# A change to a kernel

A Trainium2 kernel in Tile. Each change is traced through the code before it is run; then its result is given, and at the end why.

## The inputs

From the reference program:

~~~python
D_MODEL = 1024
BATCH = 1
SEQ = 2048
DEPTH = 1
MLA_HEADS = 8
Q_LORA_RANK = 384
KV_LORA_RANK = 128
QK_NOPE_DIM = 64
QK_ROPE_DIM = 32
V_HEAD_DIM = 64
QK_HEAD_DIM = QK_NOPE_DIM + QK_ROPE_DIM
MLA_WIDTH = MLA_HEADS * V_HEAD_DIM
Q_BLOCK = 128
ROPE_THETA = 10000.0
SGU_GROUPS = 8
SGU_GROUP_DIM = 64
SGU_WIDTH = SGU_GROUPS * SGU_GROUP_DIM
CHUNK = 128
RMS_EPS = 1e-6
LN_EPS = 1e-5
DN_ALPHA = (2.0 * DEPTH) ** 0.25
DN_BETA = (8.0 * DEPTH) ** -0.25
IN_SPLITS = (Q_LORA_RANK, KV_LORA_RANK, QK_ROPE_DIM, MLA_WIDTH,
             SGU_WIDTH, SGU_WIDTH, SGU_WIDTH, D_MODEL, D_MODEL)
IN_WIDTH = sum(IN_SPLITS)
kernel_name = "hybrid_mla_sgu_gated_deepnorm"
_first_inputs = setup_inputs
_narrow_inputs = setup_inputs
~~~

The reference program's inputs, by name, type and shape:

~~~text
x: float32 [1, 2048, 1024]
positions: int32 [1, 2048]
w_in: float32 [1, 1024, 4640]
b_in: float32 [1, 4640]
g_q: float32 [1, 384]
w_uq: float32 [1, 384, 8, 96]
g_kv: float32 [1, 128]
w_ukv: float32 [1, 128, 8, 128]
w_oa: float32 [1, 512, 1024]
sgu_ln_g: float32 [1, 512]
sgu_ln_b: float32 [1, 512]
w_s: float32 [1, 8, 128, 128]
b_s: float32 [1, 8, 128]
w_ob: float32 [1, 512, 1024]
w_out: float32 [1, 1024, 1024]
ln_g: float32 [1, 1024]
ln_b: float32 [1, 1024]
~~~

## The kernel

This version passes the check below. Lines that stand in the diff are not repeated here, as marked.

~~~python
from contextlib import ExitStack
import numpy as np
import concourse.bass as bass
import concourse.tile as tile
from concourse import mybir
from concourse._compat import with_exitstack
F32 = mybir.dt.float32
F32R = mybir.dt.float32r
BF16 = mybir.dt.bfloat16
I32 = mybir.dt.int32
AF = mybir.ActivationFunctionType
ALU = mybir.AluOpType
AX = mybir.AxisListType
PSUM = bass.MemoryType.PSUM
DRAM = bass.MemoryType.DRAM
P = 128
S = 2048
D = 1024
KD = D // P
H = 8
QR, KVR = 384, 128
DN, DR, DV = 64, 32, 64
DH = DN + DR
LAT = QR + KVR + DR
W = 512
C = 512
NT = S // P
SCALE = DH ** -0.5
RMS_EPS = 1e-6
LN_EPS = 1e-5
ALPHA = 2.0 ** 0.25
NEG = -1.0e30
INV_FREQ = [float.fromhex(v) for v in (
    '0x1.0000000000000p+0', '0x1.1feb340000000p-1', '0x1.43d1360000000p-2',
    '0x1.6c310e0000000p-3', '0x1.99999a0000000p-4', '0x1.ccab860000000p-5',
    '0x1.030dc40000000p-5', '0x1.235a720000000p-6', '0x1.47ae140000000p-7',
    '0x1.7089380000000p-8', '0x1.9e7c6e0000000p-9', '0x1.d22a500000000p-10',
# ... lines 38 to 43 stand in the diff
                        wsT, bsT, w_ab, w_out, ln_g, ln_b, out):
    nc = tc.nc
    act, dve, pool, pe, sp = nc.scalar, nc.vector, nc.gpsimd, nc.tensor, nc.sync
    def split(src, hi, lo):
# ... lines 48 to 59 stand in the diff
    krd = dram.tile([2, DR, S], F32, name="krd")
    vd = dram.tile([H, P, NT, 2 * DV], F32, name="vd")
    otd = dram.tile([W, S], F32, name="otd")
    mxd = dram.tile([W, S], F32, name="mxd")
    gd = dram.tile([MT, P, S], F32, name="gd")
    rd = dram.tile([H, S], F32, name="rd")
    cp = ctx.enter_context(tc.tile_pool(name="cp", bufs=1))
    ident = cp.tile([P, P], F32, name="ident")
    dve.memset(ident, 0.0)
    pool.affine_select(out=ident, in_=ident, compare_op=ALU.not_equal, fill=1.0,
# ... lines 70 to 87 stand in the diff
    xs = xs_cm.__enter__()
    xT_v = xT.rearrange("(k p) s -> p k s", p=P)
    xt = {}
    def load_x(c):
        hi = xp.tile([P, KD, C], F32R, tag="xh", name=f"xh{c}")
        lo = xp.tile([P, KD, C], F32R, tag="xl", name=f"xl{c}")
        for k in range(0, KD, 2):
            st = xs.tile([P, 2, C], F32, tag="st", name="xst")
            sp.dma_start(st, xT_v[:, k:k + 2, c * C:(c + 1) * C])
            for j in range(2):
                split(st[:, j, :], hi[:, k + j, :], lo[:, k + j, :])
        xt[c] = (hi, lo)
# ... lines 100 to 109 stand in the diff
        lo0 = xp.tile([P, KD, C], F32R, tag="xl", name="xl0")
        for k in range(0, KD, 2):
# ... lines 112 to 118 stand in the diff
        xt[0] = (hi0, lo0)
        blat = wp.tile([P, LAT], F32, name="blat")
        sp.dma_start(blat, b_lat.partition_broadcast(P))
        cc = wp.tile([P, NT, 16], F32, name="cc")
        sn = wp.tile([P, NT, 16], F32, name="sn")
        ns = wp.tile([P, NT, 16], F32, name="ns")
        posi = wp.tile([P, NT], I32, name="posi")
        sp.dma_start(posi, pos)
        fr = wp.tile([P, 16], F32, name="fr")
# ... lines 128 to 142 stand in the diff
            dve.scalar_tensor_tensor(ra, rb, -cst, ra, op0=ALU.mult, op1=ALU.add)
        PI = 3.1415925
        dve.tensor_scalar(ra, ra, PI, -PI, op0=ALU.min, op1=ALU.max)
        act.activation(sn, ra, AF.Sin)
        dve.tensor_scalar(rb, ra, -1.0, None, op0=ALU.mult)
        dve.tensor_tensor(rb, rb, ra, op=ALU.min)
        dve.tensor_scalar(rb, rb, float(np.pi / 2), None, op0=ALU.add)
        act.activation(cc, rb, AF.Sin)
        dve.tensor_scalar(ns, sn, -1.0, None, op0=ALU.mult)
        wqh = wp.tile([P, 3, H * DH], F32R, name="wqh")
        wql = wp.tile([P, 3, H * DH], F32R, name="wql")
        wkh = wp.tile([P, 2 * W], F32R, name="wkh")
        wkl = wp.tile([P, 2 * W], F32R, name="wkl")
        gq = wp.tile([P, 3], F32, name="gq")
        gk = wp.tile([P, 1], F32, name="gk")
        sp.dma_start(gq, g_q)
        sp.dma_start(gk, g_kv)
        for t in range(3):
            st = xs.tile([P, 2, C], F32, tag="st", name="uqs")
            v = st.rearrange("p a b -> p (a b)")[:, :H * DH]
            sp.dma_start(v, w_uq[:, t, :])
            dve.tensor_scalar(v, v, gq[:, t:t + 1], SCALE, op0=ALU.mult, op1=ALU.mult)
            split(v, wqh[:, t, :], wql[:, t, :])
        st = xs.tile([P, 2, C], F32, tag="st", name="uks")
        v = st.rearrange("p a b -> p (a b)")
        sp.dma_start(v, w_ukv)
        dve.tensor_scalar(v, v, gk, None, op0=ALU.mult)
        split(v, wkh, wkl)
        def rope(dst, src, t0, n, heads, nm):
            def tb(tab):
                a = tab[:, t0:t0 + n, :]
                if heads > 1:
                    a = a.to_broadcast([P, heads, 16])
                return a
            m = n * heads
            s4 = src.rearrange("p m (a b) -> p m a b", a=2)
            d4 = dst.rearrange("p m (a b) -> p m a b", a=2)
            t = wk.tile([P, m, 2, 16], F32, tag=f"rt{m}", name=nm)
            for a in range(2):
# ... lines 182 to 249 stand in the diff
                for f in range(3):
                    mm3(ps[:, :256], (lh[:, f, tk], ll[:, f, tk]),
# ... lines 252 to 287 stand in the diff
        wp = ph.enter_context(tc.tile_pool(name="p2w", bufs=1))
        wk = ph.enter_context(tc.tile_pool(name="p2k", bufs=2))
        ps_a = ph.enter_context(tc.tile_pool(name="p2a", bufs=3, space=PSUM))
        ps_m = ph.enter_context(tc.tile_pool(name="p2m", bufs=2, space=PSUM))
        ps_t = ph.enter_context(tc.tile_pool(name="p2t", bufs=1, space=PSUM))
        wvh = wp.tile([P, KD, W], F32R, name="wvh")
        wvl = wp.tile([P, KD, W], F32R, name="wvl")
        for k in range(0, KD, 2):
            st = xs.tile([P, 2, W], F32, tag="st", name="wvs")
            sp.dma_start(st, w_v[:, k:k + 2, :])
            split(st, wvh[:, k:k + 2, :], wvl[:, k:k + 2, :])
        def bcast(src, nm):
            t = wp.tile([P, W], F32, name=nm)
            sp.dma_start(t, src.partition_broadcast(P))
            return t
        bv, sgg, sgb = bcast(b_v, "bv"), bcast(sg_g, "sgg"), bcast(sg_b, "sgb")
        bs = wp.tile([P, H], F32, name="bs")
        sp.dma_start(bs, bsT)
        wsh = wp.tile([P, H, P], F32R, name="wsh")
        wsl = wp.tile([P, H, P], F32R, name="wsl")
        st = xs.tile([P, 2, C], F32, tag="st", name="wsst")
        v = st.rearrange("p a (b d) -> p (a b) d", d=P)
        sp.dma_start(v, wsT)
        pool.affine_select(out=v, in_=v, compare_op=ALU.is_ge, fill=0.0, base=0,
                           pattern=[[0, H], [1, P]], channel_multiplier=-1)
        split(v, wsh, wsl)
        for c in (2, 3, 0, 1):
            if c == 0:
                load_x(0)
                load_x(1)
            xh, xl = xt[c]
            vh = wk.tile([P, 4, W], F32R, tag="vh", bufs=1, name="vh")
            vl = wk.tile([P, 4, W], F32R, tag="vl", bufs=1, name="vl")
            for t in range(4):
                tk = slice(t * P, (t + 1) * P)
                ps = ps_a.tile([P, W], F32, tag="a", name="psa")
                for k in range(KD):
                    mm3(ps, (xh[:, k, tk], xl[:, k, tk]), (wvh[:, k, :], wvl[:, k, :]),
                        k == 0, k == KD - 1)
                gv = wk.tile([P, W], F32, tag="gv", bufs=3, name="gv")
                dve.tensor_tensor(gv, ps, bv, op=ALU.add)
                act.activation(gv, gv, AF.Gelu_apprx_tanh)
                bst = wk.tile([P, 6], F32, tag="bst", name="bst")
                mv = wk.tile([P, 2], F32, tag="mv", name="mv")
                rs = wk.tile([P, 1], F32, tag="rs", name="rs")
                tm = wk.tile([P, 1], F32, tag="tm", name="tm")
                dve.bn_stats(bst, gv)
                dve.bn_aggr(mv, bst)
                rsqrt(rs, mv[:, 1:2], 1.0, LN_EPS, tm, half[:, :1])
                dve.tensor_scalar(gv, gv, mv[:, 0:1], rs, op0=ALU.subtract, op1=ALU.mult)
                dve.tensor_tensor(gv, gv, sgg, op=ALU.mult)
                dve.tensor_tensor(gv, gv, sgb, op=ALU.add)
                split(gv, vh[:, t, :], vl[:, t, :])
            um = wk.tile([P, 4, W], F32, tag="um", bufs=1, name="um")
            for g2 in range(4):
                pm = ps_m.tile([P, 2, 4, 64], F32, tag="m", name="psm")
                for e in range(2):
                    g = 2 * g2 + e
                    ds = slice(g * 64, (g + 1) * 64)
                    mm3(pm[:, e], (wsh[:, g, :], wsl[:, g, :]),
                        (vh[:, :, ds], vl[:, :, ds]), True, True)
# ... lines 349 to 355 stand in the diff
                    pe.transpose(pt[:, t * P:(t + 1) * P], um[:, t, m * P:(m + 1) * P], ident)
                mo = wk.tile([P, C], F32, tag="mo", name="mo")
                act.copy(mo, pt)
                sp.dma_start(mxd[m * P:(m + 1) * P, c * C:(c + 1) * C], mo)
# ... lines 360 to 366 stand in the diff
        ps_g = ph.enter_context(tc.tile_pool(name="p3G", bufs=2, space=PSUM))
        def gates():
            for cs2 in ((0, 1), (2, 3)):
# ... lines 370 to 376 stand in the diff
                    wl = fw.tile([P, KD, P], F32R, tag="fwl", name="fwl")
# ... lines 378 to 390 stand in the diff
            Vt = kp.tile([P, NT, 2 * DV], F32R, tag="V", name="V")
            for i, K in enumerate((Kh, Kl)):
                sp.dma_start(K[:DN, :].bitcast(F32), kd[h, i])
# ... lines 394 to 410 stand in the diff
                sts = []
                for i, (k0, n) in enumerate(tiles):
# ... lines 413 to 429 stand in the diff
                for i, (k0, n) in enumerate(tiles):
# ... lines 431 to 503 stand in the diff
        wol = wp.tile([P, KD, D], F32R, name="wol")
        lng = wp.tile([P, D], F32, name="lng")
        lnb = wp.tile([P, D], F32, name="lnb")
        def load_wout(k):
            st = wk.tile([P, 2, 4, P], F32, tag="wst", name="wost")
            v = st.rearrange("p a b c -> p (a b c)")
            sp.dma_start(v, w_out[:, k, :])
            split(v, woh[:, k, :], wol[:, k, :])
        for c in range(4):
            tok = slice(c * C, (c + 1) * C)
            yah = yp.tile([P, 4, C], F32R, tag="yah", name="yah")
            yal = yp.tile([P, 4, C], F32R, tag="yal", name="yal")
            ybh = yp.tile([P, 4, C], F32R, tag="ybh", name="ybh")
            ybl = yp.tile([P, 4, C], F32R, tag="ybl", name="ybl")
# ... lines 518 to 531 stand in the diff
                fs = slice(f * P, (f + 1) * P)
                o = wk.tile([P, C], F32, tag="o", name="o")
                z = wk.tile([P, C], F32, tag="z", name="z")
# ... lines 535 to 541 stand in the diff
                dve.tensor_tensor(o, o, z, op=ALU.mult)
                split(o, yah[:, f, :], yal[:, f, :])
            mh = yp.tile([P, KD, C], F32R, tag="mh", name="mh")
            ml = yp.tile([P, KD, C], F32R, tag="ml", name="ml")
            for m in range(8):
                st = wk.tile([P, 2, 4, P], F32, tag="wst", name="wabst")
                sp.dma_start(st, w_ab[m])
                wh = wk.tile([P, 2, 4, P], F32R, tag="wh", name="wabh")
                wl = wk.tile([P, 2, 4, P], F32R, tag="wl", name="wabl")
                split(st, wh, wl)
                ga = wk.tile([P, C], F32, tag="ga", name="ga")
# ... lines 553 to 568 stand in the diff
                    load_wout(m)
            if c == 0:
                sp.dma_start(lng, ln_g.partition_broadcast(P))
                sp.dma_start(lnb, ln_b.partition_broadcast(P))
            for t in range(4):
                tk = slice(t * P, (t + 1) * P)
                row = slice(c * C + t * P, c * C + (t + 1) * P)
                xr = wk.tile([P, D], F32, tag="xr", name="xr")
                sp.dma_start(xr, x[row, :])
                bst = wk.tile([P, 2, 6], F32, tag="bst", name="bst")
                for n in range(2):
                    ns_ = slice(n * 512, (n + 1) * 512)
                    po = ps_o.tile([P, 512], F32, tag="o", name="po4")
# ... lines 582 to 598 stand in the diff
    x = np.asarray(i["x"])[0]
    w = np.asarray(i["w_in"])[0]
    b = np.asarray(i["b_in"])[0]
    wk = w.reshape(KD, P, -1)
    za, u, v, zb, ga, gb = 544, 1056, 1568, 2080, 2592, 3616
    feat = [o + P * m for o, n in ((za, 4), (u, 4), (zb, 4), (ga, 8), (gb, 8)) for m in range(n)]
    a = {
        "xT": x.T, "x": x,
        "pos": np.asarray(i["positions"])[0].reshape(NT, P).T,
        "invf": np.array(INV_FREQ, dtype=np.float32),
        "w_lat": wk[:, :, :LAT].transpose(1, 0, 2),
        "b_lat": b[:LAT],
        "w_v": wk[:, :, v:v + W].transpose(1, 0, 2),
        "b_v": b[v:v + W],
        "w_feat": np.stack([wk[:, :, o:o + P].transpose(1, 0, 2) for o in feat]),
        "b_feat": np.stack([b[o:o + P] for o in feat], axis=1),
        "g_q": np.asarray(i["g_q"])[0].reshape(3, P).T,
        "g_kv": np.asarray(i["g_kv"])[0].reshape(P, 1),
        "sg_g": np.asarray(i["sgu_ln_g"])[0], "sg_b": np.asarray(i["sgu_ln_b"])[0],
        "wsT": np.asarray(i["w_s"])[0].transpose(2, 0, 1),
        "bsT": np.asarray(i["b_s"])[0].T,
        "w_out": np.asarray(i["w_out"])[0].reshape(KD, P, D).transpose(1, 0, 2),
        "ln_g": np.asarray(i["ln_g"])[0], "ln_b": np.asarray(i["ln_b"])[0],
    }
    uq = np.asarray(i["w_uq"])[0].reshape(3, P, H, DH).transpose(1, 0, 2, 3)
    a["w_uq"] = np.concatenate([uq[..., :DN].reshape(P, 3, H * DN), uq[..., DN:].reshape(P, 3, H * DR)], axis=2)
    uk = np.asarray(i["w_ukv"])[0]
    a["w_ukv"] = np.concatenate([uk[..., :DN].reshape(P, W), uk[..., DN:].reshape(P, W)], axis=1)
    ab = np.stack([np.asarray(i["w_oa"])[0], np.asarray(i["w_ob"])[0]]).reshape(2, 4, P, 8, P)
    a["w_ab"] = ab.transpose(3, 2, 0, 1, 4)
    return {k: c(v) for k, v in a.items()}
_INS = ["xT", "x", "pos", "invf", "w_lat", "b_lat", "w_v", "b_v", "w_feat", "b_feat",
        "g_q", "w_uq", "g_kv", "w_ukv", "sg_g", "sg_b", "wsT", "bsT", "w_ab", "w_out", "ln_g", "ln_b"]
def kernel(**inputs):
    import concourse.bacc as _bacc
    from concourse.bass_utils import run_bass_kernel_spmd as _run
    laid = _layout(inputs)
    nc = _bacc.Bacc("TRN2", target_bir_lowering=False, num_devices=1)
    arrays, args = {}, []
    for name in _INS:
        a = laid[name]
        arrays[f"in_{name}_dram"] = a
        args.append(nc.dram_tensor(f"in_{name}_dram", a.shape, mybir.dt.from_np(a.dtype), kind="ExternalInput").ap())
    args.append(nc.dram_tensor("out_0_dram", (S, D), F32, kind="ExternalOutput").ap())
    with tile.TileContext(nc) as tc:
        hybrid_layer_kernel(tc, *args)
    r = _run(nc, [arrays], core_ids=[0])
    return r.results[0]["out_0_dram"].reshape(1, S, D)
~~~

## The check

Each version is built for the chip and then run in the instruction-level simulator with its race detector on. The run must end, and the outputs must be finite and agree with the reference within bounds. A version can fail by a data race, a semaphore race, a deadlock, NaN or inf, wrong values, a read of memory that it has not written, or a refusal by the build. The simulator fills memory that was never written with NaN and refuses most reads of bytes that still belong to an earlier tile. Tile gives a tile its slot at its first write; tiles of one tag take their slots in the order in which the code first writes them, while other ready work may be reordered; a deadlock over slots is found when the kernel is built.

## Change 1, to the kernel above

~~~diff
--- before.py
+++ after.py
@@ -38,6 +38,8 @@
     '0x1.0624de0000000p-10', '0x1.26d42c0000000p-11', '0x1.4b96be0000000p-12',
     '0x1.74eea60000000p-13')]
 MT_ZA, MT_U, MT_ZB, MT_GA, MT_GB, MT = 0, 4, 8, 12, 20, 28
+MT_ORDER = [m for f in range(4) for m in (MT_U + f, MT_ZB + f, MT_ZA + f)] + list(range(MT_GA, MT))
+FILL = 1.3
 @with_exitstack
 def hybrid_layer_kernel(ctx, tc, xT, x, pos, invf, w_lat, b_lat, w_v, b_v,
                         w_feat, b_feat, g_q, w_uq, g_kv, w_ukv, sg_g, sg_b,
@@ -48,12 +50,18 @@
         act.copy(hi, src)
         dve.tensor_tensor(lo, src, hi.bitcast(F32), op=ALU.subtract)
     def mm3(ps, a, b, first, last):
-        pe.matmul(ps, a[0], b[0], start=first, stop=False)
-        pe.matmul(ps, a[0], b[1], start=False, stop=False)
-        pe.matmul(ps, a[1], b[0], start=False, stop=last)
+        mm(ps, a[0], b[0], start=first, stop=False)
+        mm(ps, a[0], b[1], start=False, stop=False)
+        mm(ps, a[1], b[0], start=False, stop=last)
     def rsqrt(dst, ssum, scale, eps, tmp, half):
         dve.tensor_scalar(tmp, ssum, scale, eps, op0=ALU.mult, op1=ALU.add)
         pool.tensor_tensor(dst, tmp, half, op=ALU.pow)
+    keep = [False]
+    def inorder(ins):
+        if keep[0]:
+            tc.keep_in_program_order(ins)
+    def mm(*args, **kw):
+        inorder(pe.matmul(*args, **kw))
     dram = ctx.enter_context(tc.tile_pool(name="dram", bufs=1, space=DRAM))
     qd = dram.tile([H, 2, DH, S], F32, name="qd")
     kd = dram.tile([H, 2, DN, S], F32, name="kd")
@@ -70,18 +78,16 @@
                        base=0, pattern=[[-1, P]], channel_multiplier=1)
     ident_b = cp.tile([P, P], BF16, name="ident_b")
     dve.tensor_copy(ident_b, ident)
-    maskf = cp.tile([P, P], F32, name="maskf")
-    dve.memset(maskf, 0.0)
-    pool.affine_select(out=maskf, in_=maskf, compare_op=ALU.is_ge, fill=NEG,
+    mask_b = cp.tile([P, P], BF16, name="mask_b")
+    dve.memset(mask_b, 0.0)
+    pool.affine_select(out=mask_b, in_=mask_b, compare_op=ALU.is_ge, fill=NEG,
                        base=0, pattern=[[-1, P]], channel_multiplier=1)
-    mask_b = cp.tile([P, P], BF16, name="mask_b")
-    dve.tensor_copy(mask_b, maskf)
-    half = cp.tile([P, 16], F32, name="half")
+    half = cp.tile([P, 2], F32, name="half")
     dve.memset(half, -0.5)
     bft = cp.tile([P, MT], F32, name="bft")
     sp.dma_start(bft, b_feat)
-    ls = cp.tile([P, H, NT, 4], F32, name="ls")
-    dve.memset(ls, 0.0)
+    bfh = cp.tile([P, MT], F32, name="bfh")
+    dve.tensor_scalar(bfh, bft, 0.5, None, op0=ALU.mult)
     xp_cm = tc.tile_pool(name="xp", bufs=2, side="right")
     xp = xp_cm.__enter__()
     xs_cm = tc.tile_pool(name="xs", bufs=3, side="right")
@@ -100,10 +106,10 @@
     with ExitStack() as ph:
         wp = ph.enter_context(tc.tile_pool(name="p1w", bufs=1))
         wk = ph.enter_context(tc.tile_pool(name="p1k", bufs=2))
-        ev = ph.enter_context(tc.tile_pool(name="p1e", bufs=3))
+        ev = ph.enter_context(tc.tile_pool(name="p1e", bufs=4))
         ps_l = ph.enter_context(tc.tile_pool(name="p1l", bufs=2, space=PSUM))
-        ps_t = ph.enter_context(tc.tile_pool(name="p1t", bufs=2, space=PSUM))
-        ps_u = ph.enter_context(tc.tile_pool(name="p1u", bufs=2, space=PSUM))
+        ps_t = ph.enter_context(tc.tile_pool(name="p1t", bufs=1, space=PSUM))
+        ps_u = ph.enter_context(tc.tile_pool(name="p1u", bufs=1, space=PSUM))
         wlh = wp.tile([P, KD, LAT], F32R, name="wlh")
         wll = wp.tile([P, KD, LAT], F32R, name="wll")
         hi0 = xp.tile([P, KD, C], F32R, tag="xh", name="xh0")
@@ -112,7 +118,7 @@
             st = xs.tile([P, 2, C], F32, tag="st", name="xst")
             sp.dma_start(st, xT_v[:, k:k + 2, 0:C])
             for j in range(2):
-                ws = wk.tile([P, LAT], F32, tag="lat", bufs=3, name="wst")
+                ws = wk.tile([P, LAT], F32, tag="lat", name="wst")
                 act.dma_start(ws, w_lat[:, k + j, :])
                 split(st[:, j, :], hi0[:, k + j, :], lo0[:, k + j, :])
                 split(ws, wlh[:, k + j, :], wll[:, k + j, :])
@@ -128,15 +134,14 @@
         sp.dma_start(fr, invf.partition_broadcast(P))
         posf = wp.tile([P, NT], F32, name="posf")
         dve.tensor_copy(posf, posi)
-        ra = wp.tile([P, NT, 16], F32, name="ra")
-        rb = wp.tile([P, NT, 16], F32, name="rb")
+        ra = wk.tile([P, NT, 16], F32, tag="qr", name="ra")
+        rb = wk.tile([P, NT, 16], F32, tag="qr", name="rb")
         dve.tensor_tensor(ra, posf.unsqueeze(2).to_broadcast([P, NT, 16]),
                           fr.unsqueeze(1).to_broadcast([P, NT, 16]), op=ALU.mult)
         MAGIC = 12582912.0
         dve.tensor_scalar(rb, ra, float(1.0 / (2.0 * np.pi)), MAGIC, op0=ALU.mult, op1=ALU.add)
         dve.tensor_scalar(rb, rb, -MAGIC, None, op0=ALU.add)
         C1 = 6.28125
-        C2 = float(np.float32(2.0 * np.pi - C1).view(np.uint32) & np.uint32(0xFFFFF000))
         C2 = float(np.uint32(np.float32(2.0 * np.pi - C1).view(np.uint32) & np.uint32(0xFFFFE000)).view(np.float32))
         C3 = float(np.float32(2.0 * np.pi - C1 - C2))
         for cst in (C1, C2, C3):
@@ -182,68 +187,57 @@
                 dve.tensor_tensor(d4[:, :, a, :], s4[:, :, a, :], tb(cc), op=ALU.mult)
                 dve.tensor_tensor(t[:, :, a, :], s4[:, :, 1 - a, :], tb(ns if a == 0 else sn), op=ALU.mult)
             dve.tensor_tensor(d4, d4, t, op=ALU.add)
-        lat_n = {}
-        krb = {}
-        def latent(c, t):
+        krs = {}
+        def latent(c, ts):
             xh, xl = xt[c]
-            tk = slice(t * P, (t + 1) * P)
-            lat = wk.tile([P, LAT], F32, tag="lat", bufs=3, name="lat")
-            for h2 in range(2):
+            pss = {}
+            for t in ts:
+                for h2 in range(2):
+                    pss[t, h2] = ps_l.tile([P, 272], F32, tag=f"l{h2}", name="psl")
+            order = ([(k, t, h2) for k in range(KD) for t in ts for h2 in range(2)] if len(ts) > 1
+                     else [(k, t, h2) for t in ts for h2 in range(2) for k in range(KD)])
+            for k, t, h2 in order:
+                tk = slice(t * P, (t + 1) * P)
                 cs = slice(h2 * 272, (h2 + 1) * 272)
-                ps = ps_l.tile([P, 272], F32, tag=f"l{h2}", name="psl")
-                for k in range(KD):
-                    mm3(ps, (xh[:, k, tk], xl[:, k, tk]),
-                        (wlh[:, k, cs], wll[:, k, cs]), k == 0, k == KD - 1)
-                dve.tensor_tensor(lat[:, cs], ps, blat[:, cs], op=ALU.add)
-            sq = wk.tile([P, QR], F32, tag="sq", name="sq")
-            ss = wk.tile([P, 2], F32, tag="ss", name="ss")
-            act.activation(sq, lat[:, :QR], AF.Square, scale=float(QR ** -0.5), accum_out=ss[:, 0:1])
-            act.activation(sq[:, :KVR], lat[:, QR:QR + KVR], AF.Square, scale=float(KVR ** -0.5), accum_out=ss[:, 1:2])
-            rs = wk.tile([P, 2], F32, tag="rs", name="rs")
-            rsqrt(rs, ss, 1.0, RMS_EPS, ss, half[:, :2])
-            cn = wk.tile([P, QR + KVR], F32, tag="cn", name="cn")
-            dve.tensor_scalar(cn[:, :QR], lat[:, :QR], rs[:, 0:1], None, op0=ALU.mult)
-            dve.tensor_scalar(cn[:, QR:], lat[:, QR:QR + KVR], rs[:, 1:2], None, op0=ALU.mult)
-            kr = wk.tile([P, 1, DR], F32, tag="kr", bufs=6, name="kr")
-            rope(kr, lat[:, QR + KVR:].unsqueeze(1), 4 * c + t, 1, 1, "krt")
-            lat_n[c, t] = (cn, kr)
-        def latent_T(c, t, lh, ll, psk):
-            cn, kr = lat_n.pop((c, t))
+                mm3(pss[t, h2], (xh[:, k, tk], xl[:, k, tk]),
+                    (wlh[:, k, cs], wll[:, k, cs]), k == 0, k == KD - 1)
+            res = []
+            for t in ts:
+                lat = wk.tile([P, LAT], F32, tag="lat", name="lat")
+                for h2 in range(2):
+                    cs = slice(h2 * 272, (h2 + 1) * 272)
+                    dve.tensor_tensor(lat[:, cs], pss[t, h2], blat[:, cs], op=ALU.add)
+                sq = wk.tile([P, QR], F32, tag="sq", bufs=1, name="sq")
+                ss = wk.tile([P, 2], F32, tag="ss", name="ss")
+                act.activation(sq, lat[:, :QR], AF.Square, scale=float(QR ** -0.5), accum_out=ss[:, 0:1])
+                act.activation(sq[:, :KVR], lat[:, QR:QR + KVR], AF.Square, scale=float(KVR ** -0.5),
+                               accum_out=ss[:, 1:2])
+                rs = wk.tile([P, 2], F32, tag="rs", name="rs")
+                rsqrt(rs, ss, 1.0, RMS_EPS, ss, half[:, :2])
+                cn = wk.tile([P, QR + KVR], F32, tag="cn", name="cn")
+                dve.tensor_scalar(cn[:, :QR], lat[:, :QR], rs[:, 0:1], None, op0=ALU.mult)
+                dve.tensor_scalar(cn[:, QR:], lat[:, QR:QR + KVR], rs[:, 1:2], None, op0=ALU.mult)
+                kr = wk.tile([P, 1, DR], F32, tag="kr", bufs=6, name="kr")
+                rope(kr, lat[:, QR + KVR:].unsqueeze(1), 4 * c + t, 1, 1, "krt")
+                krs[c, t] = kr
+                res.append(cn)
+            return res
+        def latent_T(t, cn, lh, ll):
             pt = ps_t.tile([P, 4, P], F32, tag="pt", name="pt")
             for f in range(4):
                 pe.transpose(pt[:, f, :], cn[:, f * P:(f + 1) * P], ident)
             tk = slice(t * P, (t + 1) * P)
             split(pt, lh[:, :, tk], ll[:, :, tk])
+        def evict(ps, rows, dst):
+            e = ev.tile([P, 2, C], F32R, tag="e", name="e")
+            split(ps, e[:rows, 0, :], e[:rows, 1, :])
+            n = rows // dst.shape[1]
+            for j in range(n):
+                r = slice(j * dst.shape[1], (j + 1) * dst.shape[1])
+                sp.dma_start(dst[j], e[r].bitcast(F32))
         def up(c, lh, ll):
-            t0 = c * C
-            tok = slice(t0, t0 + C)
-            def evict(ps, rows, dests, n=C):
-                hi = ev.tile([P, C], F32R, tag="eh", name="eh")
-                lo = ev.tile([P, C], F32R, tag="el", name="el")
-                split(ps, hi[:rows, :n], lo[:rows, :n])
-                for r0, r1, dst in dests:
-                    sp.dma_start(dst[0], hi[r0:r1, :n].bitcast(F32))
-                    sp.dma_start(dst[1], lo[r0:r1, :n].bitcast(F32))
-            pk = ps_t.tile([DR, C], F32, tag="pt", name="pk")
-            for t in range(4):
-                pe.transpose(pk[:, t * P:(t + 1) * P], krb[c, t][:, 0, :], ident)
-            evict(pk, DR, [(0, DR, (krd[0, :, tok], krd[1, :, tok]))])
-            for j in range(4):
-                ps = ps_u.tile([P, C], F32, tag="u", name="psk")
-                cs = slice(j * P, (j + 1) * P)
-                mm3(ps, (wkh[:, cs], wkl[:, cs]), (lh[:, 3, :], ll[:, 3, :]), True, True)
-                evict(ps, P, [(e * DN, (e + 1) * DN, (kd[2 * j + e, 0, :, tok], kd[2 * j + e, 1, :, tok]))
-                              for e in range(2)])
-            for t in range(4):
-                tk = slice(t * P, (t + 1) * P)
-                ps = ps_u.tile([P, C], F32, tag="u", name="psv")
-                mm3(ps, (lh[:, 3, tk], ll[:, 3, tk]), (wkh[:, W:], wkl[:, W:]), True, True)
-                vt = ev.tile([P, H, 2, DV], F32R, tag="vt", bufs=2, name="vt")
-                p3 = ps.rearrange("p (h d) -> p h d", h=H)
-                split(p3, vt[:, :, 0, :], vt[:, :, 1, :])
-                sp.dma_start(vd[:, :, 4 * c + t, :].rearrange("h p d -> p h d"),
-                             vt.rearrange("p h a d -> p h (a d)").bitcast(F32))
-            prs = [ps_t.tile([P, C], F32, tag="pt", name="pr") for _ in range(2)]
+            tok = slice(c * C, (c + 1) * C)
+            prs = [ps_t.tile([P, C], F32, tag="pr", name="pr") for _ in range(2)]
             for t in range(4):
                 tk = slice(t * P, (t + 1) * P)
                 ps = ps_u.tile([P, C], F32, tag="u", name="psr")
@@ -252,36 +246,48 @@
                         (wqh[:, f, W:], wql[:, f, W:]), f == 0, f == 2)
                 qr = wk.tile([P, H, DR], F32, tag="qr", name="qr")
                 rope(qr, ps[:, :256].rearrange("p (h d) -> p h d", h=H), 4 * c + t, 1, H, "qrt")
+                ps = ps_u.tile([P, C], F32, tag="u", name="psk")
+                cs = slice(t * P, (t + 1) * P)
+                mm3(ps, (wkh[:, cs], wkl[:, cs]), (lh[:, 3, :], ll[:, 3, :]), True, True)
+                evict(ps, P, kd[2 * t:2 * t + 2, :, :, tok].rearrange("e i r s -> e r i s"))
+                ps = ps_u.tile([P, C], F32, tag="u", name="psv")
+                mm3(ps, (lh[:, 3, tk], ll[:, 3, tk]), (wkh[:, W:], wkl[:, W:]), True, True)
+                e = ev.tile([P, 2, C], F32R, tag="e", name="ve")
+                vt = e.rearrange("p a b -> p (a b)").rearrange("p (h i d) -> p h i d", h=H, i=2)
+                split(ps.rearrange("p (h d) -> p h d", h=H), vt[:, :, 0, :], vt[:, :, 1, :])
+                sp.dma_start(vd[:, :, 4 * c + t, :].rearrange("h p d -> p h d"),
+                             vt.rearrange("p h i d -> p h (i d)").bitcast(F32))
                 q2 = qr.rearrange("p h d -> p (h d)")
                 for e in range(2):
                     pe.transpose(prs[e][:, tk], q2[:, e * P:(e + 1) * P], ident)
-            for e in range(2):
-                evict(prs[e], P, [(j * DR, (j + 1) * DR,
-                                   (qd[4 * e + j, 0, DN:, tok], qd[4 * e + j, 1, DN:, tok]))
-                                  for j in range(4)])
-            for j in range(4):
                 ps = ps_u.tile([P, C], F32, tag="u", name="psq")
-                cs = slice(j * P, (j + 1) * P)
                 for f in range(3):
                     mm3(ps, (wqh[:, f, cs], wql[:, f, cs]), (lh[:, f, :], ll[:, f, :]), f == 0, f == 2)
-                evict(ps, P, [(e * DN, (e + 1) * DN, (qd[2 * j + e, 0, :DN, tok], qd[2 * j + e, 1, :DN, tok]))
-                              for e in range(2)])
-        pend = None
+                evict(ps, P, qd[2 * t:2 * t + 2, :, :DN, tok].rearrange("e i r s -> e r i s"))
+                if t < 3:
+                    yield
+            for e in range(2):
+                evict(prs[e], P, qd[4 * e:4 * e + 4, :, DN:, tok].rearrange("e i r s -> e r i s"))
+            pk = ps_t.tile([DR, C], F32, tag="pt", name="pk")
+            for t in range(4):
+                pe.transpose(pk[:, t * P:(t + 1) * P], krs[c, t][:, 0, :], ident)
+            evict(pk, DR, krd.unsqueeze(0)[:, :, :, tok].rearrange("e i r s -> e r i s"))
+            yield
+        pend = iter(())
         for c in range(4):
             if c > 0:
                 load_x(c)
-            lh = wk.tile([P, 4, C], F32R, tag="lh", bufs=1, name="lh")
-            ll = wk.tile([P, 4, C], F32R, tag="ll", bufs=1, name="ll")
-            for t in range(4):
-                latent(c, t)
-                krb[c, t] = lat_n[c, t][1]
-                if t > 0:
-                    latent_T(c, t - 1, lh, ll, None)
-                if t == 0 and pend is not None:
-                    up(*pend)
-            latent_T(c, 3, lh, ll, None)
-            pend = (c, lh, ll)
-        up(*pend)
+            lh = wk.tile([P, 4, C], F32R, tag="lh", name="lh")
+            ll = wk.tile([P, 4, C], F32R, tag="ll", name="ll")
+            for ts in ([(0, 1), (2,), (3,)] if c == 0 else [(0,), (1,), (2,), (3,)]):
+                cns = latent(c, ts)
+                for t in ts:
+                    next(pend, None)
+                for t, cn in zip(ts, cns):
+                    latent_T(t, cn, lh, ll)
+            pend = up(c, lh, ll)
+        for _ in pend:
+            pass
     fw_cm = tc.tile_pool(name="fw", bufs=2, side="right")
     fw = fw_cm.__enter__()
     with ExitStack() as ph:
@@ -349,7 +355,8 @@
                 for e in range(2):
                     g = 2 * g2 + e
                     ds = slice(g * 64, (g + 1) * 64)
-                    dve.tensor_scalar(um[:, :, ds], pm[:, e], bs[:, g:g + 1], None, op0=ALU.add)
+                    dve.tensor_scalar(um[:, :, ds], pm[:, e], bs[:, g:g + 1], 0.25,
+                                      op0=ALU.add, op1=ALU.mult)
             for m in range(4):
                 pt = ps_t.tile([P, C], F32, tag="t", name="ptu")
                 for t in range(4):
@@ -360,7 +367,7 @@
     with ExitStack() as ph:
         kp = ph.enter_context(tc.tile_pool(name="p3k", bufs=2))
         pp = ph.enter_context(tc.tile_pool(name="p3p", bufs=4))
-        sm = ph.enter_context(tc.tile_pool(name="p3s", bufs=4))
+        sm = ph.enter_context(tc.tile_pool(name="p3s", bufs=2))
         ps_s = ph.enter_context(tc.tile_pool(name="p3S", bufs=4, space=PSUM))
         ps_t = ph.enter_context(tc.tile_pool(name="p3T", bufs=1, space=PSUM))
         ps_o = ph.enter_context(tc.tile_pool(name="p3O", bufs=1, space=PSUM))
@@ -370,7 +377,8 @@
                 if cs2[0]:
                     load_x(2)
                     load_x(3)
-                for m in range(MT):
+                gu = {}
+                for m in MT_ORDER:
                     st = xs.tile([P, KD, P], F32, tag="st", name="fst")
                     sp.dma_start(st, w_feat[m])
                     wh = fw.tile([P, KD, P], F32R, tag="fwh", name="fwh")
@@ -378,13 +386,36 @@
                     split(st, wh, wl)
                     for c in cs2:
                         xh, xl = xt[c]
+                        tok = slice(c * C, (c + 1) * C)
                         ps = ps_g.tile([P, C], F32, tag="g", name="psg")
                         for k in range(KD):
                             mm3(ps, (wh[:, k, :], wl[:, k, :]), (xh[:, k, :], xl[:, k, :]),
                                 k == 0, k == KD - 1)
+                            if k < KD - 1:
+                                yield
                         o = fw.tile([P, C], F32, tag="fo", name="fo")
+                        if m >= MT_GA:
+                            act.activation(o, ps, AF.Tanh, scale=0.5, bias=bfh[:, m:m + 1])
+                            sp.dma_start(gd[m, :, tok], o)
+                            yield
+                            continue
                         dve.tensor_scalar(o, ps, bft[:, m:m + 1], None, op0=ALU.add)
-                        sp.dma_start(gd[m, :, c * C:(c + 1) * C], o)
+                        t = fw.tile([P, C], F32, tag="ft", name="ft")
+                        if MT_U <= m < MT_ZB:
+                            act.activation(t, o, AF.Square)
+                            dve.tensor_scalar(t, t, 0.044715, 1.0, op0=ALU.mult, op1=ALU.add)
+                            dve.tensor_tensor(t, t, o, op=ALU.mult)
+                            act.activation(t, t, AF.Tanh, scale=float(np.sqrt(2.0 / np.pi)))
+                            g = fw.tile([P, C], F32, tag="gu", bufs=3, name="gu")
+                            dve.scalar_tensor_tensor(g, t, 1.0, o, op0=ALU.add, op1=ALU.mult)
+                            gu[m - MT_U, c] = g
+                        else:
+                            act.activation(t, o, AF.Tanh, scale=0.5)
+                            dve.scalar_tensor_tensor(o, t, 1.0, o, op0=ALU.add, op1=ALU.mult)
+                            if m >= MT_ZB:
+                                dve.tensor_tensor(o, o, gu.pop((m - MT_ZB, c)), op=ALU.mult)
+                            sp.dma_start(gd[m, :, tok], o)
+                        yield
         def head(h):
             Kh = kp.tile([DH, S], F32R, tag="Kh", name="Kh")
             Kl = kp.tile([DH, S], F32R, tag="Kl", name="Kl")
@@ -394,17 +425,16 @@
                 sp.dma_start(K[DN:, :].bitcast(F32), krd[i])
             sp.dma_start(Vt.bitcast(F32), vd[h])
             return Kh, Kl, Vt
+        probs = {}
         def scores(h, hd, qc):
             Kh, Kl, Vt = hd
-            Qh = kp.tile([DH, 256], F32R, tag="Qh", name="Qh")
-            Ql = kp.tile([DH, 256], F32R, tag="Ql", name="Ql")
-            for i, Q in enumerate((Qh, Ql)):
-                sp.dma_start(Q.bitcast(F32), qd[h, i, :, qc * 256:(qc + 1) * 256])
-            res = []
+            Qt = kp.tile([DH, 2, 256], F32R, tag="Q", name="Q")
+            sp.dma_start(Qt.bitcast(F32), qd[h, :, :, qc * 256:(qc + 1) * 256].rearrange("i r s -> r i s"))
+            res = probs[h, qc] = []
             for j in range(2):
                 b = 2 * qc + j
                 L = (b + 1) * P
-                qs = slice(j * P, (j + 1) * P)
+                Qh, Ql = (Qt[:, i, j * P:(j + 1) * P] for i in range(2))
                 tiles = [(k0, min(512, L - k0)) for k0 in range(0, L, 512)]
                 mx = sm.tile([P, 4], F32, tag="mx", name="mx")
                 nm = sm.tile([P, 1], F32, tag="nm", name="nm")
@@ -413,17 +443,18 @@
                     ps = ps_s.tile([P, 512], F32, tag="s", name="pss")
                     last = i == len(tiles) - 1
                     ks = slice(k0, k0 + n)
-                    pe.matmul(ps[:, :n], Qh[:, qs], Kh[:, ks], start=True, stop=False)
-                    pe.matmul(ps[:, :n], Qh[:, qs], Kl[:, ks], start=False, stop=False)
-                    pe.matmul(ps[:, :n], Ql[:, qs], Kh[:, ks], start=False, stop=not last)
+                    mm(ps[:, :n], Qh, Kh[:, ks], start=True, stop=False)
+                    mm(ps[:, :n], Qh, Kl[:, ks], start=False, stop=False)
+                    mm(ps[:, :n], Ql, Kh[:, ks], start=False, stop=not last)
                     if last:
-                        pe.matmul(ps[:, n - P:n], ident_b, mask_b, start=False, stop=True)
+                        mm(ps[:, n - P:n], ident_b, mask_b, start=False, stop=True)
                     if len(tiles) == 1:
                         dve.tensor_reduce(nm, ps[:, :n], axis=AX.X, op=ALU.max, negate=True)
                     else:
                         dve.tensor_reduce(mx[:, i:i + 1], ps[:, :n], axis=AX.X, op=ALU.max)
                     sts.append(ps)
-                    yield
+                    if not last:
+                        yield 3 * n / 2.4
                 if len(tiles) > 1:
                     dve.tensor_reduce(nm, mx[:, :len(tiles)], axis=AX.X, op=ALU.max, negate=True)
                 pr = pp.tile([P, S], F32, tag="p", name="pr")
@@ -431,73 +462,96 @@
                     act.activation(pr[:, k0:k0 + n], sts[i][:, :n], AF.Exp, bias=nm,
                                    accum_out=ls[:, h, b, i:i + 1])
                 res.append(pr)
-            probs[h, qc] = res
-        probs = {}
+                yield 3 * n / 2.4
         def weighted(h, hd, qc):
             Vt = hd[2]
             pr = probs.pop((h, qc))
             po = ps_o.tile([P, 256], F32, tag="o", name="po")
             nk = 2 * (qc + 1)
+            def pv(k, ph_, pl_):
+                for i in range(2):
+                    q0 = P if (k == nk - 2 and i == 1) else 0
+                    mm(po[:, q0:], Vt[:, k + i, :], ph_[:, i, q0:], start=k + i == 0, stop=False)
+                    mm(po[:, q0:], Vt[:, k + i, :], pl_[:, i, q0:], start=False, stop=k + i == nk - 1)
+            pend = None
             for k in range(0, nk, 2):
+                if pend:
+                    pv(*pend)
                 pt = ps_t.tile([P, 2, 256], F32, tag="t", name="pt")
-                ph_ = pp.tile([P, 2, 256], F32R, tag="ph", bufs=3, name="ph")
-                pl_ = pp.tile([P, 2, 256], F32R, tag="pl", bufs=3, name="pl")
+                ph_ = pp.tile([P, 2, 256], F32R, tag="ph", bufs=2, name="ph")
+                pl_ = pp.tile([P, 2, 256], F32R, tag="pl", bufs=2, name="pl")
                 last = k == nk - 2
                 for i in range(2):
                     for j in range(2):
                         if last and i == 1 and j == 0:
                             continue
-                        pe.transpose(pt[:, i, j * P:(j + 1) * P], pr[j][:, (k + i) * P:(k + i + 1) * P], ident)
+                        inorder(pe.transpose(pt[:, i, j * P:(j + 1) * P],
+                                             pr[j][:, (k + i) * P:(k + i + 1) * P], ident))
                 if last:
                     split(pt[:, 0, :], ph_[:, 0, :], pl_[:, 0, :])
                     split(pt[:, 1, P:], ph_[:, 1, P:], pl_[:, 1, P:])
                 else:
                     split(pt, ph_, pl_)
-                for i in range(2):
-                    q0 = P if (last and i == 1) else 0
-                    pe.matmul(po[:, q0:], Vt[:, k + i, :], ph_[:, i, q0:], start=k + i == 0, stop=False)
-                    pe.matmul(po[:, q0:], Vt[:, k + i, :], pl_[:, i, q0:], start=False, stop=k + i == nk - 1)
-                yield
+                pend = (k, ph_, pl_)
+                yield 8 * 109.0
+            pv(*pend)
             o1 = sm.tile([DV, 256], F32, tag="o1", name="o1")
             o2 = sm.tile([DV, 256], F32, tag="o2", name="o2")
             act.copy(o1, po[DV:, :])
             dve.tensor_tensor(o2, po[:DV, :], o1, op=ALU.add)
             sp.dma_start(otd[h * DV:(h + 1) * DV, qc * 256:(qc + 1) * 256], o2)
+            yield 1.0
         def attention():
+            order = [(h, qc if h % 2 == 0 else 7 - qc) for h in range(H) for qc in range(8)]
+            hds = {0: head(0)}
             prev = None
-            hds = {0: head(0)}
-            order = [(h, qc) for h in range(H) for qc in range(8)]
-            for h, qc in order:
-                if qc == 0 and h + 1 < H:
+            for n, (h, qc) in enumerate(order + [(None, None)]):
+                if h is not None and n % 8 == 1 and h + 1 < H:
                     hds[h + 1] = head(h + 1)
-                a = scores(h, hds[h], qc)
-                b = weighted(*prev) if prev else iter(())
-                while True:
-                    da = next(a, 1)
-                    db = next(b, 1)
-                    if da and db:
-                        break
-                    yield
-                prev = (h, hds[h], qc)
-            for _ in weighted(*prev):
-                yield
-        for _ in attention():
-            pass
+                a = scores(h, hds[h], qc) if h is not None else iter(())
+                b = weighted(prev[0], hds[prev[0]], prev[1]) if prev else iter(())
+                na = sum((2 * qc + j) // 4 + 1 for j in range(2)) if h is not None else 1
+                nb = prev[1] + 2 if prev else 1
+                ia = ib = 0
+                while ia < na or ib < nb:
+                    if ib >= nb or (ia < na and ia * nb <= ib * na):
+                        ia += 1
+                        cost = next(a, None)
+                    else:
+                        ib += 1
+                        cost = next(b, None)
+                    if cost is not None:
+                        yield cost
+                assert next(a, None) is None and next(b, None) is None
+                prev = (h, qc)
+        ls = sm.tile([P, H, NT, 4], F32, tag="ls", bufs=1, name="ls")
+        dve.memset(ls, 0.0)
+        fill = gates()
+        keep[0] = True
+        credit = 0.0
+        for cost in attention():
+            credit += cost * FILL
+            while credit > 0.0:
+                credit -= 650.0
+                next(fill, None)
         l1 = sm.tile([P, H * NT], F32, tag="l1", bufs=1, name="l1")
         dve.tensor_reduce(l1, ls.rearrange("p h b i -> p (h b) i"), axis=AX.X, op=ALU.add)
+        dve.tensor_scalar(l1, l1, 2.0, None, op0=ALU.mult)
         pl1 = ps_t.tile([P, P], F32, tag="t", name="pl1")
         pe.transpose(pl1, l1, ident)
         r1 = sm.tile([P, P], F32, tag="r1", bufs=1, name="r1")
         dve.reciprocal(r1, pl1)
         sp.dma_start(rd.rearrange("h (b q) -> (h b) q", q=P), r1)
-        gates()
+        left = sum(1 for _ in fill)
+        keep[0] = False
+        print("steps of gates left:", left)
     fw_cm.__exit__(None, None, None)
     xs_cm.__exit__(None, None, None)
     xp_cm.__exit__(None, None, None)
     with ExitStack() as ph:
+        yp = ph.enter_context(tc.tile_pool(name="p4y", bufs=1))
+        wk = ph.enter_context(tc.tile_pool(name="p4k", bufs=2))
         wp = ph.enter_context(tc.tile_pool(name="p4w", bufs=1))
-        wk = ph.enter_context(tc.tile_pool(name="p4k", bufs=2))
-        yp = ph.enter_context(tc.tile_pool(name="p4y", bufs=1))
         ps_a = ph.enter_context(tc.tile_pool(name="p4a", bufs=2, space=PSUM))
         ps_o = ph.enter_context(tc.tile_pool(name="p4o", bufs=3, space=PSUM))
         woh = wp.tile([P, KD, D], F32R, name="woh")
@@ -518,14 +572,9 @@
             for f in range(4):
                 fs = slice(f * P, (f + 1) * P)
                 y = wk.tile([P, C], F32, tag="y", name="y")
-                u = wk.tile([P, C], F32, tag="o", name="u")
                 z = wk.tile([P, C], F32, tag="z", name="zb")
                 sp.dma_start(y, mxd[fs, tok])
-                sp.dma_start(u, gd[MT_U + f, :, tok])
                 sp.dma_start(z, gd[MT_ZB + f, :, tok])
-                act.activation(u, u, AF.Gelu_apprx_tanh)
-                act.activation(z, z, AF.Silu)
-                dve.tensor_tensor(y, y, u, op=ALU.mult)
                 dve.tensor_tensor(y, y, z, op=ALU.mult)
                 split(y, ybh[:, f, :], ybl[:, f, :])
             for f in range(4):
@@ -535,7 +584,6 @@
                 r = wk.tile([P, C], F32, tag="r", name="r")
                 sp.dma_start(o, otd[fs, tok])
                 sp.dma_start(z, gd[MT_ZA + f, :, tok])
-                act.activation(z, z, AF.Silu)
                 for e in range(2):
                     sp.dma_start(r[e * DV:(e + 1) * DV, :], rd[2 * f + e, tok].partition_broadcast(DV))
                 dve.tensor_tensor(o, o, r, op=ALU.mult)
@@ -553,16 +601,14 @@
                 gb = wk.tile([P, C], F32, tag="gb", name="gb")
                 sp.dma_start(ga, gd[MT_GA + m, :, tok])
                 sp.dma_start(gb, gd[MT_GB + m, :, tok])
-                act.activation(ga, ga, AF.Sigmoid)
-                act.activation(gb, gb, AF.Sigmoid)
                 pb = ps_a.tile([P, C], F32, tag="b", name="pb")
                 pa = ps_a.tile([P, C], F32, tag="a", name="pa")
                 for f in range(4):
                     mm3(pb, (wh[:, 1, f, :], wl[:, 1, f, :]), (ybh[:, f, :], ybl[:, f, :]), f == 0, f == 3)
                 for f in range(4):
                     mm3(pa, (wh[:, 0, f, :], wl[:, 0, f, :]), (yah[:, f, :], yal[:, f, :]), f == 0, f == 3)
-                dve.tensor_tensor(gb, gb, pb, op=ALU.mult)
-                dve.tensor_tensor(ga, ga, pa, op=ALU.mult)
+                dve.scalar_tensor_tensor(gb, gb, 1.0, pb, op0=ALU.add, op1=ALU.mult)
+                dve.scalar_tensor_tensor(ga, ga, 1.0, pa, op0=ALU.add, op1=ALU.mult)
                 dve.tensor_tensor(ga, ga, gb, op=ALU.add)
                 split(ga, mh[:, m, :], ml[:, m, :])
                 if c == 0:
@@ -582,17 +628,15 @@
                     for k in range(KD):
                         mm3(po, (mh[:, k, tk], ml[:, k, tk]), (woh[:, k, ns_], wol[:, k, ns_]),
                             k == 0, k == KD - 1)
-                    dve.scalar_tensor_tensor(xr[:, ns_], xr[:, ns_], ALPHA, po, op0=ALU.mult, op1=ALU.add)
+                    dve.scalar_tensor_tensor(xr[:, ns_], xr[:, ns_], 2.0 * ALPHA, po, op0=ALU.mult, op1=ALU.add)
                     dve.bn_stats(bst[:, n, :], xr[:, ns_])
                 mv = wk.tile([P, 2], F32, tag="mv", name="mv")
                 rs = wk.tile([P, 1], F32, tag="rs", name="rs")
-                nb = wk.tile([P, 1], F32, tag="nb", name="nb")
                 tm = wk.tile([P, 1], F32, tag="tm", name="tm")
                 dve.bn_aggr(mv, bst)
-                rsqrt(rs, mv[:, 1:2], 1.0, LN_EPS, tm, half[:, :1])
-                dve.tensor_scalar(xr, xr, mv[:, 0:1], rs, op0=ALU.subtract, op1=ALU.mult)
-                dve.tensor_tensor(xr, xr, lng, op=ALU.mult)
-                dve.tensor_tensor(xr, xr, lnb, op=ALU.add)
+                rsqrt(rs, mv[:, 1:2], 1.0, 4.0 * LN_EPS, tm, half[:, :1])
+                dve.scalar_tensor_tensor(xr, xr, mv[:, 0:1], lng, op0=ALU.subtract, op1=ALU.mult)
+                dve.scalar_tensor_tensor(xr, xr, rs, lnb, op0=ALU.mult, op1=ALU.add)
                 sp.dma_start(out[row, :], xr)
 def _layout(i):
     c = np.ascontiguousarray
~~~

### Trace

1. Hunks in order.
- Constants: `MT_ORDER`, `FILL`. Helpers: `mm`, `inorder`, `keep`.
- cp pool: `mask_b` filled directly in BF16, `half` cut to [P,2], `bfh` added, `ls` moved to phase 3.
- Phase 1 pools: `ev` bufs 4, `ps_t` and `ps_u` bufs 1, `ra`/`rb` under tag "qr", `lat` two slots.
- Phase 1 code: `latent` takes several t, `latent_T` takes `cn`, `evict` merges hi and lo, `up` becomes a generator, `lh`/`ll` get two slots.
- Phase 2: `um` is scaled by 0.25.
- - Phase 3: `sm` bufs 2, `gates` becomes a generator with tanh forms and tags "ft", "gu"; `Q` merged; `weighted` delays its matmuls; the `qc` order zigzags from head to head; `l1` is doubled.
- Phase 4: activations removed, `1.0 +` forms, doubled ALPHA, 4·LN_EPS, fused layer norm.

2. Constants and cp. `MT_ORDER` gives 4,8,0, 5,9,1, 6,10,2, 7,11,3, then 12..27: all 28. `half` is read as `[:, :2]` and `[:, :1]`; two columns suffice. NEG lies within BF16's exponent range, and GpSimd works here on SBUF only. `bfh` comes from `bft` after its DMA. `keep_in_program_order` is a builder call whose body is not printed; nothing is concluded from it.

3. Phase 1 PSUM. `ps_l` has tags l0 and l1 with 2 slots each, so 4 banks. `ps_t` has "pt" and "pr" at bufs 1, so 2 banks. `ps_u` has "u", 1 bank. The sum is 7 of 8, so there is space.

4. Does one "pr" slot serve `up`? The line is `prs = [ps_t.tile([P, C], F32, tag="pr", name="pr") for _ in range(2)]`, with no `bufs=` of its own, and the pool is `tile_pool(name="p1t", bufs=1, space=PSUM)`. Both tiles share a single slot. By hand, for c = 0:
- t=0, e=0: `pe.transpose(prs[0][:, 0:128], ...)` is the first write of prs[0] and takes the slot.
- t=0, e=1: `pe.transpose(prs[1][:, 0:128], ...)` is the first write of prs[1]. It needs the slot released by prs[0].
- prs[0] is written again at t=1 (128:256), t=2 and t=3 (384:512), and is last read by `evict(prs[0], P, qd[0:4, ...])` after the loop. Its release depends on all of these.

5. Can reordering free it? PE order is not pinned here (`keep[0]` is False), so the scheduler might run all four prs[0] transposes and its evict before any prs[1] transpose. The t=1 transpose for e=0 needs `qr` of t=1. `qr` has tag "qr" in `wk`, two slots. `qr` of t=0 stays live until prs[1]'s t=0 transpose reads `q2[:, 128:256]`. `qr` of t=1 takes the second slot and likewise stays live until prs[1]'s t=1 transpose. `qr` of t=2 needs a third slot: its first write is in `rope`, which must wait for `qr` of t=0. That waits for prs[1], prs[1] waits for prs[0]'s release, and prs[0] waits for its t=2 transpose, which reads `qr` of t=2. The cycle closes whatever order is chosen.

6. Is the old usage a counterexample? The old code took both `pr` tiles from tag "pt" with `ps_t` at bufs 2, so two slots held them. The change drops to one without a per-tile override. Nothing before trip c = 0 of `up` avoids it.

7. `kr` has bufs 6. Four of chunk c live until `pk`, which is traced after `latent(c+1, (3,))`, making eight. Here the `pk` transposes need only old `kr` tiles and "pt" in its turn, neither of which needs the blocked `kr`, so reordering can free this one. It is a risk, not a certain fault.

8. Would the build refuse for space first? Phase 1 bytes per partition: wp 34816+2176+3072+192+18432+8192+64 = 66944. wk: lat 4352, rt8 2048, rt1 256, sq 1536, cn 4096, kr 768, qr 2048, lh/ll 32768, small 128 = 48000. ev 16384, xp 65536, xs 12288, cp 1312. Total 210464 against about 212,800: it fits.
Phase 3: kp 53248, pp 40960, sm 7296, xp 65536, xs 12288, fw 30720, cp 1312 = 211360: it fits too. PSUM is 4+1+1+2 = 8.

9. Shapes. For `kd`, dst is [2,64,2,512] and rows 128 give n = 2. For `qd` rope it is [4,32,2,512], n = 4. For `krd` it is [1,32,2,512], n = 1. `ve` flattens to 1024 = 8·2·64. Each matches its SBUF slice, so tracing does not stop here.

10. Phase 3 generators. `scores` yields once per tile, b//4+1, equal to `na`. `weighted` yields qc+1 times and then once, equal to `nb`. At n%8 == 1 the uses of head h-1 are finished, so two K slots serve. "p" holds 2+2 of 4. "ph" holds the pending pair, consumed before the next. "gu" holds two of three. These close on their counts.

11. Scales. The U result is 2·gelu, ZB gives 2·silu, and 0.25 on `um` restores the product. ZA is doubled and `l1` is doubled. GA and GB give 2·sigmoid, so the sum is doubled; 2·ALPHA and 4·LN_EPS match. `(xr-mean)*lng*rs+lnb` is the same norm. The stored `gd` rows for U are no longer read. Each PSUM operand is the single one of its Vector instruction, which the Trainium skill's PSUM page requires.

12. Weighing. The values, spaces and indices hold. The certain fault is the two simultaneously live "pr" tiles in one slot, in the first `up(0, ...)`, together with the two "qr" slots, which close the cycle. No PSUM data is misread, since Tile waits for the release instead of overwriting. The forecast is that the scheduler finds the cycle over slots while building.

Verdict before the run: it deadlocks (chance of passing: 3 in 100).

### Result

The version deadlocked.

~~~text
DeadlockException: Deadlock detected!
Tile pr_633 (needed by I-669, InstMatmult from kernel.py::262) is waiting for a slot of tag 'pr' (without tag= or offset=, a tile's tag is its name) of pool 'p1t' (bufs=1); all of that tag's slots are held by pr_632.
Tile psk_907 (needed by I-908, InstMatmult from kernel.py::64) is waiting for a slot of tag 'u' of pool 'p1u' (bufs=1); all of that tag's slots are held by psr_890.
Tile qr_900 (needed by I-902, InstTensorTensor from kernel.py::187) is waiting for a slot of tag 'qr' (without tag= or offset=, a tile's tag is its name) of pool 'p1k' (bufs=2); all of that tag's slots are held by qr_644, qr_772.
Tile pt_1092 (needed by I-1093, InstMatmult from kernel.py::228) is waiting for a slot of tag 'pt' (without tag= or offset=, a tile's tag is its name) of pool 'p1t' (bufs=1); all of that tag's slots are held by pk_1083.
Tile wvs_2496 (needed by I-2497, InstDMACopy from kernel.py::303) is waiting for a slot of tag 'st' of pool 'xs' (bufs=3); all of that tag's slots are held by wvs_2484, wvs_2488, wvs_2492.
Tile cn_1317 (needed by I-1318, InstTensorScalarPtr from kernel.py::218) is waiting for a slot of tag 'cn' (without tag= or offset=, a tile's tag is its name) of pool 'p1k' (bufs=2); all of that tag's slots are held by cn_1008, cn_1187.
Tile kr_1448 (needed by I-1450, InstTensorTensor from kernel.py::187) is waiting for a slot of tag 'kr' (without tag= or offset=, a tile's tag is its name) of pool 'p1k' (bufs=6); all of that tag's slots are held by kr_1011, kr_1190, kr_1320, kr_625, kr_755, kr_883.
Tile lat_1563 (needed by I-1564, InstTensorTensor from kernel.py::209) is waiting for a slot of tag 'lat' (without tag= or offset=, a tile's tag is its name) of pool 'p1k' (bufs=2); all of that tag's slots are held by lat_1307, lat_1435.
Tile psl_1822 (needed by I-1824, InstMatmult from kernel.py::64) is waiting for a slot of tag 'l0' of pool 'p1l' (bufs=2); all of that tag's slots are held by psl_1513, psl_1692.
[cut]
~~~

## Trying a fix

Steps 4 and 5 found this fault: `pr_633` is prs[1], waiting for the single 'pr' slot held by `pr_632`, prs[0], while `qr_900` waits behind `qr_644` and `qr_772`. A second 'pr' slot is needed; step 3 leaves one bank for it.

~~~diff
--- before.py
+++ after.py
@@ -238,5 +238,5 @@
         def up(c, lh, ll):
             tok = slice(c * C, (c + 1) * C)
-            prs = [ps_t.tile([P, C], F32, tag="pr", name="pr") for _ in range(2)]
+            prs = [ps_t.tile([P, C], F32, tag="pr", bufs=2, name="pr") for _ in range(2)]
             for t in range(4):
                 tk = slice(t * P, (t + 1) * P)
~~~

With two slots each t can transpose into both `prs` tiles, so its `qr` is released and t=2 proceeds. PSUM in phase 1 becomes 4 + 1 + 2 + 1 = 8 banks, exactly full. The six `kr` slots look sufficient, because the `pk` transposes need no blocked `kr`. The main remaining risk is a fault hidden behind this one, in the ordered matmuls of phase 3 or in the nearly full SBUF. A pass is likely. Chance of passing: 86 in 100.

The patched version passed the check.

The check passed, so with two `pr` slots the cycle is gone, and the `kr` doubt and the feared later faults did not show; the patched version was not run on a chip. The patch cures the fault: both `prs` tiles stay live together, as the loop needs. It adds no ordering and keeps the whole change, but it gives up the spare PSUM bank of phase 1, now full at 8.

## Why change 1 failed

The check states that a tile takes its slot at its first write; the slot comes free only after the tile's last use. So tiles that are filled in turn inside one loop each need a slot of their own, unless every earlier one can be finished first, and the two `qr` slots prevent that. Before the change `ps_t` had `bufs=2`, so the list of two had two slots under tag "pt".

On a chip. The build stops while the instructions are being ordered, so no program exists and nothing reaches a chip.

The trace in hindsight. The forecast was right, and steps 4 and 5 decided it. The sums of step 8 hold on a recount, 210464 and 211360 in total, and the patch adds only PSUM, so the passing build bears out that both phases fit. Step 3's 7 of 8 banks left exactly the one that the repair took. Step 7's doubt over "kr" is settled by the pass of the patched version: six slots suffice. Step 11's "The stored `gd` rows for U are no longer read" misdescribes the code: the U branch of `gates` puts `g` in `gu` and has no `sp.dma_start` to `gd`, so those rows are not stored either. The values are not affected.

To carry over. When a pool's `bufs` is cut, count for each tag the tiles that are live together, above all tiles made in a list and filled in turn inside one loop, and follow whether the first can be released before the second's first write.
